# A change to a kernel

A Trainium2 kernel in Tile for eight cores. Each change is traced through the code before it is run; then its result is given, and at the end why.

## The inputs

From the reference program:

~~~python
D_MODEL = 1024
BATCH = 1
SEQ = 1024
DEPTH = 1
CHUNK = 64
N_META = 16
ATTN_HEADS = 8
ATTN_HEAD_DIM = 64
ATTN_WIDTH = ATTN_HEADS * ATTN_HEAD_DIM
Q_BLOCK = 128
SSM_WIDTH = 512
SSM_GROUP = 16
SSM_GROUPS = SSM_WIDTH // SSM_GROUP
SSM_STATE = 64
D_FF = 2816
CONV_WIDTH = 3
RMS_EPS = 1e-6
SPLITS = (ATTN_WIDTH, 2 * ATTN_WIDTH, 3 * ATTN_WIDTH, 3 * ATTN_WIDTH + ATTN_HEADS,
          3 * ATTN_WIDTH + ATTN_HEADS + SSM_WIDTH)
IN_WIDTH = 3 * ATTN_WIDTH + ATTN_HEADS + SSM_WIDTH + 2 * D_MODEL
kernel_name = "hybrid_fox_s5_convffn_meta"
_drawn_inputs = setup_float32
def setup_float32(seed: int = 0) -> dict:
    key = jax.random.key(0)
    ks = jax.random.split(key, 24)
    f32 = jnp.float32
    n = lambda k, shape, s: jax.random.normal(k, shape, f32) * s
    L = DEPTH
    log_dt = jax.random.uniform(ks[13], (L, SSM_GROUPS), f32, math.log(1e-3), math.log(1e-1))
    lam_im = jnp.broadcast_to(math.pi * jnp.arange(SSM_STATE, dtype=f32), (L, SSM_GROUPS, SSM_STATE))
    return {
        "x": jax.random.normal(ks[0], (BATCH, SEQ, D_MODEL), f32),
        "meta_tokens": n(ks[1], (N_META, D_MODEL), 1.0),
        "norm_mix_g": 1.0 + n(ks[2], (L, D_MODEL), 0.02),
        "w_in": n(ks[3], (L, D_MODEL, IN_WIDTH), D_MODEL ** -0.5),
        "b_forget": 2.0 + n(ks[4], (L, ATTN_HEADS), 0.5),
        "w_attn_out": n(ks[5], (L, ATTN_WIDTH, D_MODEL), ATTN_WIDTH ** -0.5),
        "ssm_lambda_re": -0.5 + n(ks[6], (L, SSM_GROUPS, SSM_STATE), 0.01),
        "ssm_lambda_im": lam_im + n(ks[7], (L, SSM_GROUPS, SSM_STATE), 0.01),
        "ssm_b_re": n(ks[8], (L, SSM_GROUPS, SSM_STATE, SSM_GROUP), (2 * SSM_GROUP) ** -0.5),
        "ssm_b_im": n(ks[9], (L, SSM_GROUPS, SSM_STATE, SSM_GROUP), (2 * SSM_GROUP) ** -0.5),
        "ssm_c_re": n(ks[10], (L, SSM_GROUPS, SSM_GROUP, SSM_STATE), SSM_STATE ** -0.5),
        "ssm_c_im": n(ks[11], (L, SSM_GROUPS, SSM_GROUP, SSM_STATE), SSM_STATE ** -0.5),
        "ssm_d": n(ks[12], (L, SSM_WIDTH), 1.0),
        "ssm_log_dt": log_dt,
        "w_glu": n(ks[14], (L, SSM_WIDTH, 2 * D_MODEL), SSM_WIDTH ** -0.5),
        "w_o": n(ks[15], (L, D_MODEL, D_MODEL), D_MODEL ** -0.5),
        "norm_ffn_g": 1.0 + n(ks[16], (L, D_MODEL), 0.02),
        "w_ffn_up": n(ks[17], (L, D_MODEL, 2 * D_FF), D_MODEL ** -0.5),
        "ffn_conv_w": n(ks[18], (L, CONV_WIDTH, 2 * D_FF), CONV_WIDTH ** -0.5),
        "ffn_conv_b": n(ks[19], (L, 2 * D_FF), 0.01),
        "w_ffn_down": n(ks[20], (L, D_FF, D_MODEL), D_FF ** -0.5),
        "norm_final_g": 1.0 + n(ks[21], (D_MODEL,), 0.02),
    }
def setup_float32(seed=0):
    import zlib
    import numpy as np
    out = dict(_drawn_inputs(seed))
    spreads = {}
    factors = {'norm_mix_g': 6.29,
     'ssm_lambda_re': 8.0,
     'ssm_lambda_im': 2.953,
     'ssm_b_re': 4.144,
     'ssm_b_im': 4.179,
     'ssm_c_re': 4.199,
     'ssm_c_im': 4.172,
     'ssm_log_dt': 3.037,
     'norm_ffn_g': 4.012,
     'ffn_conv_b': 8.0,
     'norm_final_g': 2.747}
    for name, (base, spread) in spreads.items():
        noise = np.random.default_rng([zlib.crc32(name.encode()), seed]).standard_normal(out[name].shape)
        drawn = base * np.exp(spread * noise) if base else spread * noise
        out[name] = __import__('jax').numpy.asarray(drawn.astype(out[name].dtype))
    for name, factor in factors.items():
        out[name] = (out[name] * factor).astype(out[name].dtype)
    return out
def setup_inputs():
    return {k: jnp.asarray(v).astype(jnp.bfloat16) for k, v in setup_float32(0).items()}
~~~

## The kernel

This version passes the check below.

~~~python
import math
from concourse import bass, mybir
from concourse.libnrt import PhysicalAddress, get_dma_mask_from_physical, logical_to_physical_core_id
from concourse.masks import make_identity
BF = mybir.dt.bfloat16
F32 = mybir.dt.float32
ACT = mybir.ActivationFunctionType
ALU = mybir.AluOpType
AX = mybir.AxisListType
D = 1024
L = 1040
NM = 16
KT = 8
CH4 = [(0, 272), (272, 256), (528, 256), (784, 256)]
NF = 22
NRING = 11
NRING2 = 11
EPS = 1e-6
MAGIC = 12582912.0
NEG = -1e30
TILES = [(128 * i, min(128, L - 128 * i)) for i in range(9)]
CH = [(0, 512), (512, 512), (1024, 16)]
R3 = [(0, 3), (3, 3), (6, 2)]
DEP = mybir.DependencyInfo(mybir.DependencyClass.Sync, mybir.DependencyReason.DATA)
def _ins(i):
    return getattr(i, 'ins', i)
def input_shard_spec():
    return {}
def kernel(tc, ins, outs):
    nc = tc.nc
    V, S, G, T, SY = nc.vector, nc.scalar, nc.gpsimd, nc.tensor, nc.sync
    pid = nc.partition_id()
    out = outs[0]
    from contextlib import ExitStack
    es = ExitStack()
    with es:
        sb = es.enter_context(tc.tile_pool(name="sb", bufs=1))
        cur = [sb]
        def tl(shape, dt, name, pool=None, **kw):
            return (pool or cur[0]).tile(shape, dt, name=name, **kw)
        kw = dict(allow_slow_non_contiguous=True)
        gx = tl([128, 2, 8, 130], BF, "gx")
        az = tl([128, 8, 130], BF, "az")
        xnT = tl([128, KT, L], BF, "xnT")
        def ovl(ap2, lo, n):
            a = ap2[:, lo : lo + n]
            return bass.AP(a.tensor, a.offset, [list(a.ap[0]), [128, 8], [1, n]])
        def a2a(dst, src, sem, acq):
            inc = cc.remote_dma_broadcast_einops(dst, src, remote_sem=sem, rearrange="R p S f -> S p R f")
            cc.wait_inc(sem, inc, acquire=[acq])
        ms = tc.manual_schedule()
        ms.__enter__()
        ident = tl([128, 128], BF, "ident")
        make_identity(nc, ident[:])
        ones_f = tl([128, 128], F32, "ones_f")
        V.memset(ones_f[:], 1.0)
        ones_b = tl([128, 128], BF, "ones_b")
        V.memset(ones_b[:], 1.0)
        tri = tl([128, 128], F32, "tri")
        G.affine_select(out=tri[:], in_=ones_f[:], pattern=[[1, 128]], compare_op=ALU.is_ge, fill=0.0, base=0, channel_multiplier=-1)
        zer = tl([128, 128], BF, "zer")
        V.memset(zer[:], 0.0)
        msk = tl([128, 128], BF, "msk")
        G.affine_select(out=msk[:], in_=zer[:], pattern=[[-1, 128]], compare_op=ALU.is_ge, fill=NEG, base=0, channel_multiplier=1)
        epsb = tl([128, 1], F32, "epsb")
        V.memset(epsb[:], EPS)
        idx = tl([128, 147], F32, "idx")
        G.iota(idx[:, 0:9], [[1, 9]], base=0, channel_multiplier=0, allow_small_or_imprecise_dtypes=True)
        G.iota(idx[:, 9:139], [[8, 130]], base=0, channel_multiplier=0, allow_small_or_imprecise_dtypes=True)
        G.iota(idx[:, 139:147], [[-1, 8]], base=7, channel_multiplier=0, allow_small_or_imprecise_dtypes=True)
        x = ins["x"][0]
        meta = ins["meta_tokens"]
        gmr = tl([8, 2, 128], BF, "gmr")
        S.dma_start(out=gmr[:, 0], in_=ins["norm_mix_g"].rearrange("o (k p) -> (o k) p", p=128))
        w_in = ins["w_in"][0].rearrange("(k p) n -> p k n", p=128)
        wall = tl([128, KT, 514], BF, "wall")
        V.memset(wall[:, :, 193:194], 0.0)
        SY.dma_start_transpose(out=xnT[:, :, 16:144], in_=x[0:128, :])
        SY.dma_start_transpose(out=xnT[:, :, 0:16], in_=meta[:, :])
        SY.dma_start_transpose(out=xnT[:, :, 144:272], in_=x[128:256, :])
        for lo, hi in ((256, 512), (512, 768), (768, 1024)):
            SY.dma_start_transpose(out=xnT[:, :, 16 + lo : 16 + hi], in_=x[lo:hi, :])
        for dst, base in ((0, 0), (64, 512), (128, 1024), (194, 1544)):
            S.dma_start(out=wall[:, :, dst : dst + 64], in_=w_in[:, :, bass.ds(pid * 64 + base, 64)])
        S.dma_start(out=wall[:, :, 192:193], in_=w_in[:, :, bass.ds(pid + 1536, 1)], **kw)
        lre = tl([128, 2], BF, "lre")
        lim = tl([128, 2], BF, "lim")
        ldt = tl([128, 2], BF, "ldt")
        bre = tl([128, 2, 16], BF, "bre")
        bim = tl([128, 2, 16], BF, "bim")
        cre = tl([32, 2, 64], BF, "cre")
        cim = tl([32, 2, 64], BF, "cim")
        g4 = bass.ds(pid * 4, 4)
        for h in range(2):
            src = ins["ssm_log_dt"][:, g4].rearrange("o (p g) -> o g p", g=2)[:, h, :]
            G.dma_start(out=ldt[64 * h : 64 * h + 64, :], in_=src.to_broadcast([64, 2]), **kw)
        G.dma_start(out=lre[:], in_=ins["ssm_lambda_re"][0, g4, :].rearrange("(p g) n -> (g n) p", g=2), **kw)
        G.dma_start(out=lim[:], in_=ins["ssm_lambda_im"][0, g4, :].rearrange("(p g) n -> (g n) p", g=2), **kw)
        G.dma_start(out=bre[:], in_=ins["ssm_b_re"][0, g4].rearrange("(p g) n c -> (g n) p c", g=2), **kw)
        G.dma_start(out=bim[:], in_=ins["ssm_b_im"][0, g4].rearrange("(p g) n c -> (g n) p c", g=2), **kw)
        for t, nm in ((cre, "ssm_c_re"), (cim, "ssm_c_im")):
            for p in range(2):
                src = ins[nm][0, bass.ds(pid * 4 + 2 * p, 2)].rearrange("g c n -> c g n")
                SY.dma_start(out=t[16 * p : 16 * p + 16], in_=src, **kw)
        bfg = tl([128, 1], BF, "bfg")
        SY.dma_start(out=bfg[:], in_=ins["b_forget"][:, bass.ds(pid, 1)].to_broadcast([128, 1]), **kw)
        dc1 = tl([32, 2], BF, "dc1")
        SY.dma_start(out=dc1[:], in_=ins["ssm_d"][0, bass.ds(pid * 64, 64)].rearrange("(p h) -> h p", p=2), **kw)
        for j in range(2):
            SY.dma_start(
                out=wall[:, :, 258 + 128 * j : 386 + 128 * j],
                in_=w_in[:, :, bass.ds(pid * 128 + 2056 + 1024 * j, 128)],
            )
        ms.__exit__(None, None, None)
        wat = tl([128, 4, D], BF, "wat")
        wgl = tl([128, 4, 2 * D], BF, "wgl")
        wo = tl([128, 8, D], BF, "wo")
        for h in range(2):
            SY.dma_start(out=wgl[:, 2 * h : 2 * h + 2], in_=ins["w_glu"][0, 256 * h : 256 * h + 256].rearrange("(k p) n -> p k n", p=128))
        SY.dma_start(out=wat[:], in_=ins["w_attn_out"][0].rearrange("(k p) n -> p k n", p=128))
        cvr = tl([44, 4, 128], BF, "cvr")
        SY.dma_start(out=cvr[:, 0:3], in_=ins["ffn_conv_w"][0].rearrange("j (f p) -> f j p", p=128))
        SY.dma_start(out=cvr[:, 3], in_=ins["ffn_conv_b"][0].rearrange("(f p) -> f p", p=128))
        SY.dma_start(out=gmr[:, 1], in_=ins["norm_ffn_g"].rearrange("o (k p) -> (o k) p", p=128))
        gl = tl([128, D], BF, "gl")
        SY.dma_start(out=gl[:], in_=ins["norm_final_g"].rearrange("(o d) -> o d", o=1).to_broadcast([128, D]), **kw)
        for h in range(2):
            SY.dma_start(out=wo[:, 4 * h : 4 * h + 4], in_=ins["w_o"][0, 512 * h : 512 * h + 512].rearrange("(k p) n -> p k n", p=128))
        rg = es.enter_context(tc.tile_pool(name="rg", bufs=NRING))
        w_up = ins["w_ffn_up"][0].rearrange("(k p) n -> p k n", p=128)
        sent = []
        def fetch(o, i):
            d = SY.dma_start(out=o, in_=i)
            if len(sent) >= 2:
                tc.add_manual_dep(_ins(d), _ins(sent[-2]).name, DEP)
            sent.append(d)
        order = []
        for g in range(NF // 2):
            order += [("u", g, 0), ("u", g, 1)] + ([("d", g - 1, 0)] if g else [])
        order.append(("d", NF // 2 - 1, 0))
        wt = {}
        def load(key, pool, name):
            kind, g, h = key
            w = wt[key] = pool.tile([128, 2048], BF, name=name)
            if kind == "u":
                fetch(w[:].rearrange("p (k n) -> p k n", k=KT), w_up[:, :, 2816 * h + 256 * g : 2816 * h + 256 * g + 256])
            else:
                fetch(w[:].rearrange("p (t n) -> p t n", t=2), ins["w_ffn_down"][0, 256 * g : 256 * g + 256, :].rearrange("(t p) n -> p t n", p=128))
        for key in order[0:NRING]:
            load(key, rg, "rg")
        psA = tc.tile_pool(name="psA", bufs=2, space=bass.MemoryType.PSUM)
        ps = psA.__enter__()
        def two():
            return ps.tile([128, 2, 512], F32, name="two")
        turn = [0]
        def one(dt=F32, w=512):
            turn[0] ^= 1
            return ps.tile([128, w], dt, name="pa" if turn[0] else "pb", bufs=1)
        def other(dt=F32, w=512):
            return ps.tile([128, w], dt, name="other")
        tm_cm = tc.tile_pool(name="tm", bufs=1)
        tm = tm_cm.__enter__()
        cur[0] = tm
        ms = tc.manual_schedule()
        ms.__enter__()
        def flat(t):
            return t[:].rearrange("a b c -> a (b c)")
        def bc(col, n):
            return col.unsqueeze(2).to_broadcast([col.shape[0], 2, n])
        NI = 147
        f2 = [128, 2]
        gmf = tl([128, KT, 2], BF, "gmf")
        lr, li, dt, aa, th, thn, u1, qa, qb, den, qre, qim = (
            tl(f2, F32, n) for n in "lr li dt aa th thn u1 qa qb den qre qim".split()
        )
        mag = tl([128, 2, NI], F32, "mag")
        ang = tl([128, 2, 2, NI], F32, "ang")
        angn = tl([128, 2, 2, NI], F32, "angn")
        sn = tl([128, 2, 2, NI], F32, "sn")
        sink = sn[:, 0, :, 9:139]
        cosk = sn[:, 1, :, 9:139]
        pw = tl([128, 2, 2, 17], F32, "pw")
        npw = tl([128, 2, 2, 17], F32, "npw")
        v1 = pw[:, 0, :, 1]
        bm = tl([128, 2, 2, 2, 16], F32, "bm")
        bmb = tl([128, 2, 2, 32], BF, "bmb")
        cm = tl([128, 2, 2, 2, 16], F32, "cm")
        tb = tl([128, 2, 2, 16], F32, "tb")
        cl = tl([128, 2, 2, 12, 32], BF, "cl")
        bv = tl([128, 2, 2, 8, 32], BF, "bv")
        tt1 = tl([128, 2, 9, 32], F32, "tt1")
        tt2 = tl([128, 2, 9, 32], F32, "tt2")
        q1 = tl([128, L], BF, "q1")
        k1 = tl([128, L], BF, "k1")
        q2 = tl([128, L], BF, "q2")
        k2 = tl([128, L], BF, "k2")
        rsB = tl([128, 1056], F32, "rsB")
        rsT = tl([32, 1056], F32, "rsT")
        rs = tl([128, 9], F32, "rs")
        va = tl([128, 9, 64], BF, "va")
        zf = tl([128, 9], F32, "zf")
        lf = tl([128, 9], F32, "lf")
        l1 = tl([128, 9], F32, "l1")
        bff = tl([128, 1], F32, "bff")
        rsU = tl([128, 260], F32, "rsU")
        ub = tl([128, 2, 260], BF, "ub")
        gt = tl([128, 2, L], BF, "gt")
        azs = tl([128, L], BF, "azs")
        w1 = tl([128, 2, 2, 2, 128], BF, "w1")
        w3 = tl([128, 2, 2, 128], BF, "w3")
        dcf = tl([128, 2], F32, "dcf")
        dgm = tl([128, 2, 128], BF, "dgm")
        st = tl([128, 2, 2, 131], BF, "st")
        xs = tl([128, 2, 260], F32, "xs")
        ya, yb, sa, sbt = (tl([128, 2, 130], F32, n) for n in "ya yb sa sbt".split())
        m1, m2, m3, m4 = ang[:, 0, :, 0:130], ang[:, 1, :, 0:130], angn[:, 0, :, 0:130], angn[:, 1, :, 0:130]
        inc_ = tl([128, 10], F32, "inc_")
        ncum = tl([128, 9], F32, "ncum")
        sp = tl([128, 9, 3], BF, "sp")
        nm = tl([128, 10], F32, "nm")
        dmy = tl([128, 1], F32, "dmy")
        dena = tl([128, 10], F32, "dena")
        xlT = sb.tile([128, 8, 130], BF, name="xlT")
        for t, v in ((rs, 1.0), (zf, 0.0), (bm, 0.0), (cm, 0.0)):
            V.memset(t[:], v)
        V.memset(cl[:, :, :, 0:3, :], 0.0)
        V.memset(rsB[0:32, L:1056], 1.0)
        V.memset(inc_[:, 0:1], 0.0)
        V.memset(st[:, :, :, 0:1], 0.0)
        V.memset(q1[64:67, :], 1.0)
        def gain(eng, lo, hi):
            eng.tensor_tensor(wall[:, :, lo:hi], wall[:, :, lo:hi], gmf[:, :, 1:2].to_broadcast([128, KT, hi - lo]), ALU.mult)
        sqs = {}
        def square(c, eng):
            c0, n = CH4[c]
            sqs[c] = tm.tile([128, KT, 272], BF, name="sq", bufs=2)
            a = xnT[:, :, c0 : c0 + n]
            if eng is S:
                S.activation(sqs[c][:, :, 0:n], a, ACT.Square)
            else:
                V.tensor_tensor(sqs[c][:, :, 0:n], a, a, ALU.mult)
        pqs = []
        def proj(c):
            c0, n = CH4[c]
            if c % 2 == 0:
                pqs.append(two())
            pq = pqs[-1][:, c % 2, 0:n]
            for k in range(KT):
                T.matmul(pq, lhsT=wall[:, k, 0:128], rhs=xnT[:, k, c0 : c0 + n], start=(k == 0), stop=(k == KT - 1))
        def ssq(c):
            c0, n = CH4[c]
            pn = (one, other)[c % 2]()
            for k in range(KT):
                T.matmul(pn[:, 0:n], lhsT=ones_b[:], rhs=sqs[c][:, k, 0:n], start=(k == 0), stop=(k == KT - 1))
            S.activation(rsB[:, c0 : c0 + n], pn[:, 0:n], ACT.Abs_reciprocal_sqrt, scale=1.0 / D, bias=epsb[:])
        def rcol(c):
            c0, n = CH4[c]
            a, e = (c0 + 31) // 32 * 32, (c0 + n + 31) // 32 * 32
            if c == 3:
                e = 1024
                V.transpose(rsT[:, 1024:1056], rsB[0:32, 1024:1056])
            V.transpose(rsT[:, a:e], rsB[0:32, a:e])
        qks = {}
        def qmul(c):
            c0, n = CH4[c]
            qks[c] = tm.tile([128, 272], F32, name="qk", bufs=4)
            V.tensor_tensor(qks[c][:, 0:n], pqs[c // 2][:, c % 2, 0:n], rsB[:, c0 : c0 + n], ALU.mult)
        def qcopy(c):
            c0, n = CH4[c]
            S.copy(q1[0:64, c0 : c0 + n], qks[c][0:64, 0:n])
            S.copy(k2[0:64, c0 : c0 + n], qks[c][64:128, 0:n])
        def qsplit(c, eng):
            c0, n = CH4[c]
            sl = slice(c0, c0 + n)
            eng.tensor_tensor(q2[0:64, sl], qks[c][0:64, 0:n], q1[0:64, sl], ALU.subtract)
            eng.tensor_copy(k2[64:128, sl], k2[0:64, sl])
            eng.tensor_tensor(k2[64:128, sl], qks[c][64:128, 0:n], k2[64:128, sl], ALU.subtract)
            eng.tensor_copy(k1[0:64, sl], k2[0:64, sl])
            eng.tensor_copy(q2[64:128, sl], q1[0:64, sl])
        def cpx(dst, m, a, pa, b, pb):
            A = a.rearrange("z p h c -> z p (h c)").unsqueeze(2).to_broadcast([128, 2, m, 32])
            B = b.rearrange("z p h c -> z p (h c)").unsqueeze(2).to_broadcast([128, 2, m, 32])
            G.tensor_tensor(tt1[:, :, 0:m, :], A, pa.unsqueeze(3).to_broadcast([128, 2, m, 32]), ALU.mult)
            G.tensor_tensor(tt2[:, :, 0:m, :], B, pb.unsqueeze(3).to_broadcast([128, 2, m, 32]), ALU.mult)
            G.tensor_tensor(dst, tt1[:, :, 0:m, :], tt2[:, :, 0:m, :], ALU.add)
        gq = []
        def gate_mm(j, c):
            c0, n = CH4[c]
            pg = ps.tile([128, 512], F32, name="pb", bufs=1)
            for k in range(KT):
                T.matmul(pg[:, 0:n], lhsT=wall[:, k, 258 + 128 * j : 386 + 128 * j], rhs=xnT[:, k, c0 : c0 + n], start=(k == 0), stop=(k == KT - 1))
            gq.append((j, c, pg))
        gss = {}
        def gate_mul(i):
            j, c, pg = gq[i]
            c0, n = CH4[c]
            gs = gss[i] = tm.tile([128, 272], F32, name="gs", bufs=2)
            V.tensor_tensor(gs[:, 0:n], pg[:, 0:n], rsB[:, c0 : c0 + n], ALU.mult)
        def gate_act(i):
            j, c, pg = gq[i]
            c0, n = CH4[c]
            S.activation(gt[:, j, c0 : c0 + n], gss[i][:, 0:n], ACT.Tanh, scale=0.5)
        pt = one(BF, 1024)
        T.transpose(pt[:, 0:8], gmr[:, 0], ident[0:8, 0:8])
        V.tensor_scalar(gmf[:, :, 0], pt[:, 0:8], 0.125, None, ALU.mult)
        V.tensor_copy(gmf[:, :, 1], pt[:, 0:8])
        S.activation(dt[:], ldt[:], ACT.Exp)
        wqk = wall[:, :, 0:128].rearrange("a k (h c) -> a k h c", h=2)
        V.tensor_tensor(wqk, wqk, gmf[:].unsqueeze(3).to_broadcast([128, KT, 2, 64]), ALU.mult)
        V.tensor_copy(lr[:], lre[:])
        V.tensor_copy(li[:], lim[:])
        V.tensor_tensor(aa[:], lr[:], dt[:], ALU.mult)
        V.scalar_tensor_tensor(th[:], li[:], 1.0 / (2.0 * math.pi), dt[:], ALU.mult, ALU.mult)
        V.tensor_scalar(thn[:], th[:], MAGIC, MAGIC, ALU.add, ALU.subtract)
        V.tensor_tensor(th[:], th[:], thn[:], ALU.subtract)
        for p in range(2):
            S.activation(mag[:, p, :], idx[:], ACT.Exp, scale=aa[:, p : p + 1])
        S.activation(dmy[:], epsb[:], ACT.Sin)
        square(0, V)
        proj(0)
        for p in range(2):
            for q in range(2):
                V.tensor_scalar(ang[:, q, p, :], idx[:], th[:, p : p + 1], 0.25 * q, ALU.mult, ALU.add)
        V.tensor_scalar(angn[:], ang[:], MAGIC, MAGIC, ALU.add, ALU.subtract)
        V.tensor_tensor(ang[:], ang[:], angn[:], ALU.subtract)
        S.activation(sn[:], ang[:], ACT.Sin, scale=6.283185)
        ssq(0)
        square(1, V)
        proj(1)
        V.tensor_tensor(qa[:], lr[:], lr[:], ALU.mult)
        V.tensor_tensor(qb[:], li[:], li[:], ALU.mult)
        V.tensor_tensor(den[:], qa[:], qb[:], ALU.add)
        V.reciprocal(den[:], den[:])
        gain(V, 128, 258)
        for q in range(2):
            G.tensor_tensor(pw[:, q, :, 0:9], mag[:, :, 0:9], sn[:, q, :, 0:9], ALU.mult)
            G.tensor_tensor(pw[:, q, :, 9:17], mag[:, :, 139:147], sn[:, q, :, 139:147], ALU.mult)
        G.tensor_scalar(npw[:], pw[:], -1.0, None, ALU.mult)
        V.tensor_scalar(u1[:], pw[:, 1, :, 1], -1.0, None, ALU.add)
        V.tensor_tensor(qa[:], u1[:], lr[:], ALU.mult)
        V.tensor_tensor(qb[:], v1, li[:], ALU.mult)
        V.tensor_tensor(qa[:], qa[:], qb[:], ALU.add)
        V.tensor_tensor(qre[:], qa[:], den[:], ALU.mult)
        V.tensor_tensor(qb[:], u1[:], li[:], ALU.mult)
        V.tensor_tensor(qa[:], v1, lr[:], ALU.mult)
        V.tensor_tensor(qa[:], qa[:], qb[:], ALU.subtract)
        V.tensor_tensor(qim[:], qa[:], den[:], ALU.mult)
        for q, (b0, b1, op) in enumerate(((bre, bim, ALU.subtract), (bim, bre, ALU.add))):
            V.tensor_tensor(tb[:, 0], b0[:], bc(qre[:], 16), ALU.mult)
            V.tensor_tensor(tb[:, 1], b1[:], bc(qim[:], 16), ALU.mult)
            for h in range(2):
                hs = slice(64 * h, 64 * h + 64)
                V.tensor_tensor(bm[hs, q, :, h, :], tb[hs, 0], tb[hs, 1], op)
        square(2, S)
        ssq(1)
        square(3, V)
        proj(2)
        for q, t in enumerate((cre, cim)):
            pt = (one, other)[q](BF, 1024)
            T.transpose(pt[:, 0:32], t[:].rearrange("a g n -> a (g n)"), ident[0:32, 0:32])
            for h in range(2):
                hs = slice(64 * h, 64 * h + 64)
                (S.copy if q else V.tensor_copy)(cm[hs, q, :, h, :], pt[hs, 0:32].rearrange("a (p c) -> a p c", p=2))
        ssq(2)
        proj(3)
        ssq(3)
        S.activation(l1[:, 0:1], epsb[:], ACT.Softplus)
        cpx(bv[:, 0], 8, bm[:, 0], pw[:, 1, :, 9:17], bm[:, 1], npw[:, 0, :, 9:17])
        cpx(bv[:, 1], 8, bm[:, 0], pw[:, 0, :, 9:17], bm[:, 1], pw[:, 1, :, 9:17])
        for i in range(4):
            G.tensor_copy(dcf[32 * i : 32 * i + 32], dc1[:])
        for p in range(2):
            G.tensor_scalar(dgm[:, p], ident[:], dcf[:, p : p + 1], None, ALU.mult)
        G.memset(az[0:1, 0, 0:1], 0.0)
        cc_cm = tc.collective(replica_groups=[list(range(8))], sems=3, shared_outs=[gx[:], az[:]])
        cc = cc_cm.__enter__()
        sems = list(cc.sems)
        pvs = []
        for t0, nt, mk in ((0, 5, one), (5, 4, other)):
            pv = mk()
            for i in range(t0, t0 + nt):
                p0, n = TILES[i]
                o = pv[0:n, 65 * (i - t0) : 65 * (i - t0) + 65]
                for k in range(KT):
                    T.matmul(o, lhsT=xnT[:, k, p0 : p0 + n], rhs=wall[:, k, 128:193], start=(k == 0), stop=(k == KT - 1))
            pvs.append((t0, nt, pv))
        vparts = []
        for t0, nt, pv in pvs:
            pvv = pv[:, 0 : 65 * nt].rearrange("a (c e) -> a c e", e=65)
            for n, a, b in ((128, 0, nt if t0 == 0 else 3),) + (((16, 3, 4),) if t0 else ()):
                vparts.append((n, pvv[0:n, a:b], slice(t0 + a, t0 + b), b - a))
        V.tensor_copy(bff[:], bfg[:])
        for c in range(4):
            rcol(c)
            qmul(c)
        for j in range(4):
            V.tensor_copy(rs[32 * j : 32 * j + 32, 0:8], rsT[:, 32 * j : 1024 : 128])
        V.tensor_copy(rs[0:16, 8:9], rsT[0:16, 1024:1025])
        for n, pz, ts, w in vparts:
            V.tensor_tensor(zf[0:n, ts], pz[:, :, 64], rs[0:n, ts], ALU.mult)
        V.tensor_scalar(zf[:], zf[:], bff[:], None, ALU.add)
        qcopy(0)
        S.activation(l1[:], zf[:], ACT.Softplus, scale=-1.0)
        for c in range(1, 4):
            qcopy(c)
        S.activation(dmy[:], epsb[:], ACT.Exp)
        for j in range(4):
            S.copy(rsU[32 * j : 32 * j + 32, :], rsB[32 * j : 32 * j + 32, j:L:4])
        gain(V, 258, 386)
        gain(G, 386, 514)
        cpx(cl[:, 0, :, 3:12, :], 9, cm[:, 0], pw[:, 1, :, 0:9], cm[:, 1], npw[:, 0, :, 0:9])
        qsplit(2, G)
        V.memset(zf[:], 0.0)
        V.tensor_scalar(zf[:, 0:8], l1[:, 0:8], -1.0, None, ALU.mult)
        V.tensor_scalar(zf[0:16, 8:9], l1[0:16, 8:9], -1.0, None, ALU.mult)
        qsplit(0, V)
        pu = ps.tile([128, 2, 512], F32, name="two")
        def umm(p):
            for k in range(KT):
                for j in range(4):
                    T.matmul(
                        pu[32 * j : 32 * j + 32, p, 0:260],
                        lhsT=wall[:, k, 194 + 32 * p : 226 + 32 * p],
                        rhs=xnT[:, k, j::4],
                        start=(k == 0),
                        stop=(k == KT - 1),
                        tile_position=(0, 32 * j),
                    )
        umm(0)
        pk = one()
        T.matmul(pk[:, 0:9], lhsT=tri[:], rhs=zf[:], start=True, stop=True)
        T.matmul(pk[:, 16:25], lhsT=ones_f[:], rhs=zf[:], start=True, stop=True)
        umm(1)
        V.tensor_tensor_scan(inc_[:, 1:10], ones_f[:, 0:9], pk[:, 16:25], 0.0, ALU.mult, ALU.add)
        V.scalar_tensor_tensor(ncum[:], inc_[:, 0:9], -1.0, pk[:, 0:9], ALU.mult, ALU.subtract)
        V.tensor_copy(sp[:, :, 0], ncum[:])
        for n, pz, ts, w in vparts[:1]:
            V.tensor_tensor(va[0:n, ts, :], pz[:, :, 0:64], rs[0:n, ts].unsqueeze(2).to_broadcast([n, w, 64]), ALU.mult)
        V.tensor_tensor(ncum[:], ncum[:], sp[:, :, 0], ALU.subtract)
        V.tensor_copy(sp[:, :, 1], ncum[:])
        for n, pz, ts, w in vparts[1:]:
            V.tensor_tensor(va[0:n, ts, :], pz[:, :, 0:64], rs[0:n, ts].unsqueeze(2).to_broadcast([n, w, 64]), ALU.mult)
        V.tensor_tensor(ncum[:], ncum[:], sp[:, :, 1], ALU.subtract)
        V.tensor_copy(sp[:, :, 2], ncum[:])
        V.tensor_tensor(ub[:], pu[:, 0:2, 0:260], rsU[:].unsqueeze(1).to_broadcast([128, 2, 260]), ALU.mult)
        V.tensor_copy(bmb[:].rearrange("a q p c -> a (q p c)"), bm[:].rearrange("a q p h c -> a (q p h c)"))
        pt = one(BF, 1024)
        for q in range(2):
            for p in range(2):
                for b in range(2):
                    o = 128 * (4 * q + 2 * p + b)
                    T.transpose(pt[:, o : o + 128], bv[:, q, p, 4 * b : 4 * b + 4, :].rearrange("a s c -> a (s c)"), ident[:])
        pr = two()
        px8 = one()
        prs = []
        for lo, tiles, o in ((0, range(0, 4), pr[:, 0]), (512, range(4, 8), pr[:, 1]), (1024, range(8, 9), px8[:])):
            for i in tiles:
                p0, n = TILES[i]
                T.matmul(o[64:67, p0 - lo : p0 - lo + n], lhsT=sp[0:n, i, :], rhs=ident[0:n, 0:n], start=True, stop=True)
            prs.append((lo, min(512, L - lo), o))
        for q, (lo, w, o) in enumerate(prs):
            S.copy(k1[64:67, lo : lo + w], o[64:67, 0:w])
        Ss, Ps, PTs, Os = {}, {}, {}, {}
        def scores(i):
            p0, n = TILES[i]
            w = p0 + n
            wt_ = min(w, 1024)
            pS = two()
            pX = None
            segs = [(flat(pS), c0, min(wt_, c0 + 512), 0) for c0 in range(0, wt_, 512)]
            if w > 1024:
                pX = ps.tile([128, 512], F32, name="pb", bufs=1)
                segs.append((pX, 1024, w, 1024))
            qs = slice(p0, w)
            for pt_, c0, c1, off in segs:
                dg = c1 == w
                o = pt_[0:n, c0 - off : c1 - off]
                T.matmul(o, lhsT=q2[:, qs], rhs=k2[:, c0:c1], start=True, stop=False)
                T.matmul(o, lhsT=q1[0:67, qs], rhs=k1[0:67, c0:c1], start=False, stop=not dg)
                if dg:
                    T.matmul(pt_[0:n, p0 - off : w - off], lhsT=ident[0:n, 0:n], rhs=msk[0:n, 0:n], start=False, stop=True)
            Ss[i] = (pS, pX, n, w, wt_)
        def mx(i):
            pS, pX, n, w, wt_ = Ss[i]
            a = nm[0:n, i : i + 1]
            V.tensor_reduce(a, flat(pS)[0:n, 0:wt_], AX.X, ALU.max, negate=True)
            if pX is not None:
                V.tensor_reduce(nm[0:n, 9:10], pX[0:n, 0 : w - 1024], AX.X, ALU.max, negate=True)
                V.tensor_tensor(a, a, nm[0:n, 9:10], ALU.min)
        def ex(i):
            pS, pX, n, w, wt_ = Ss[i]
            a = nm[0:n, i : i + 1]
            P = Ps[i] = tm.tile([128, L], BF, name="P", bufs=3)
            S.activation(P[0:n, 0:wt_], flat(pS)[0:n, 0:wt_], ACT.Exp, bias=a, accum_out=dena[0:n, i : i + 1])
            if pX is not None:
                S.activation(P[0:n, 1024:w], pX[0:n, 0 : w - 1024], ACT.Exp, bias=a, accum_out=dena[0:n, 9:10])
        def rec(i):
            n, w = Ss[i][2], Ss[i][3]
            d = dena[0:n, i : i + 1]
            if w > 1024:
                V.tensor_tensor(d, d, dena[0:n, 9:10], ALU.add)
            V.reciprocal(d, d)
        def tr(i):
            n = TILES[i][1]
            pT = ps.tile([128, 1024], BF, name="pa", bufs=1)
            for j in range(i + 1):
                k0, kn = TILES[j]
                T.transpose(pT[0:kn, n * j : n * j + n], Ps[i][0:n, k0 : k0 + kn], ident[0:n, 0:n])
            PT = PTs[i] = tm.tile([128, 1024], BF, name="PT", bufs=3)
            nb = min(i + 1, 8)
            S.copy(PT[:, 0 : n * nb], pT[:, 0 : n * nb])
            if i == 8:
                S.copy(PT[0:16, 128:144], pT[0:16, 128:144])
        def pv_(i):
            p0, n = TILES[i]
            pO = other()
            for j in range(i + 1):
                kn = TILES[j][1]
                T.matmul(pO[0:n, 0:64], lhsT=PTs[i][0:kn, n * j : n * j + n], rhs=va[0:kn, j, :], start=(j == 0), stop=(j == i))
            rec(i)
            Os[i] = tm.tile([128, 64], BF, name="ao", bufs=3)
            V.tensor_scalar(Os[i][0:n, :], pO[0:n, 0:64], dena[0:n, i : i + 1], 2.0, ALU.mult, ALU.mult)
        def tr2(i):
            p0, n = TILES[i]
            pO = other(BF, 1024)
            T.transpose(pO[0:64, 0:n], Os[i][0:n, :], ident[0:n, 0:n])
            V.tensor_copy(azs[0:64, p0 : p0 + n], pO[0:64, 0:n])
        def s5_px():
            for q in range(2):
                px = other()
                for p in range(2):
                    for b in range(2):
                        T.matmul(px[:, 130 * p : 130 * p + 130], lhsT=w1[:, q, p, b, :], rhs=ub[:, p, b::2], start=(b == 0), stop=(b == 1))
                S.copy(xs[:, q], px[:, 0:260])
        def s5_rot1():
            xre = xs[:, 0].rearrange("a (p k) -> a p k", p=2)
            xim = xs[:, 1].rearrange("a (p k) -> a p k", p=2)
            G.tensor_tensor(m1[:], xre, cosk, ALU.mult)
            G.tensor_tensor(m2[:], xim, sink, ALU.mult)
            G.tensor_tensor(ya[:], m1[:], m2[:], ALU.add)
            V.tensor_tensor(m3[:], xim, cosk, ALU.mult)
            V.tensor_tensor(m4[:], xre, sink, ALU.mult)
            V.tensor_tensor(yb[:], m3[:], m4[:], ALU.subtract)
        def s5_scan():
            for p in range(2):
                rho = mag[:, p, 8:9].to_broadcast([128, 130])
                V.tensor_tensor_scan(sa[:, p, :], rho, ya[:, p, :], 0.0, ALU.mult, ALU.add)
                V.tensor_tensor_scan(sbt[:, p, :], rho, yb[:, p, :], 0.0, ALU.mult, ALU.add)
            G.tensor_tensor(m1[:], sa[:], cosk, ALU.mult)
            G.tensor_tensor(m2[:], sbt[:], sink, ALU.mult)
            G.tensor_tensor(st[:, 0, :, 1:131], m1[:], m2[:], ALU.subtract)
            V.tensor_tensor(m3[:], sa[:], sink, ALU.mult)
            V.tensor_tensor(m4[:], sbt[:], cosk, ALU.mult)
            V.tensor_tensor(st[:, 1, :, 1:131], m3[:], m4[:], ALU.add)
        def s5_w3():
            p3 = other()
            for p in range(2):
                for d in range(2):
                    o = 128 * (2 * p + d)
                    if d == 0:
                        T.matmul(p3[:, o : o + 128], lhsT=ident[:], rhs=dgm[:, p, :], start=True, stop=False)
                    for q in range(2):
                        for i in range(4):
                            m0 = 3 + 4 * d - i
                            T.matmul(
                                p3[32 * i : 32 * i + 32, o : o + 128],
                                lhsT=bmb[:, q, p, :],
                                rhs=cl[:, q, p, m0 : m0 + 4, :].rearrange("a s c -> a (s c)"),
                                start=(q == 0 and d == 1),
                                stop=(q == 1),
                                tile_position=(0, 32 * i),
                            )
            S.copy(w3[:].rearrange("a p d c -> a (p d c)"), p3[:])
        yraw = []
        def s5_y(b3, nq):
                if not yraw:
                    yraw.append(tm.tile([128, 1088], F32, name="sq", bufs=2))
                py = other()
                for qi in range(b3, b3 + nq):
                    b, j = qi // 4, qi % 4
                    js = slice(32 * j, 32 * j + 32)
                    for q in range(2):
                        for p in range(2):
                            T.matmul(
                                py[64 + 32 * p : 96 + 32 * p, 130 * (qi - b3) : 130 * (qi - b3) + 130],
                                lhsT=cl[:, q, p, 4 + 4 * b + j, :], rhs=st[:, q, p, 0:130], start=(q == 0), stop=False, tile_position=(0, 64 + 32 * p),
                            )
                    for b2 in range(b + 1):
                        for p in range(2):
                            T.matmul(
                                py[64 + 32 * p : 96 + 32 * p, 130 * (qi - b3) : 130 * (qi - b3) + 130],
                                lhsT=w3[:, p, b - b2, js], rhs=ub[:, p, b2::2], start=False, stop=(b2 == b), tile_position=(0, 64 + 32 * p),
                            )
                return lambda: V.tensor_copy(yraw[0][64:128, 130 * b3 : 130 * (b3 + nq)], py[64:128, 0 : 130 * nq])
        NT = 9
        ok = lambda i: 0 <= i < NT
        gates = [(0, 2), (0, 3), (1, 0), (1, 1), (1, 2), (1, 3)]
        S.copy(w1[:].rearrange("a q p b m -> a (q p b m)"), pt[:])
        seq = [1, 0, 3, 4, 5, 6, 7, 8, 2]
        def at(f, t):
            if 0 <= t < NT:
                f(seq[t])
        scores(seq[0])
        mx(seq[0])
        ex(seq[0])
        gate_mm(0, 0)
        s5_px()
        scores(seq[1])
        mx(seq[1])
        gate_mul(0)
        gate_act(0)
        qsplit(1, V)
        gate_mm(0, 1)
        s5_rot1()
        cpx(cl[:, 1, :, 3:12, :], 9, cm[:, 0], npw[:, 0, :, 0:9], cm[:, 1], npw[:, 1, :, 0:9])
        qsplit(3, G)
        late = []
        def warm(n):
            w = ps.tile([128, 512], F32, name="pb", bufs=1)
            for i in range(n):
                T.matmul(w[:], lhsT=ident[:], rhs=wgl[:, 0, 0:512], start=True, stop=True)
        for t in range(NT + 3):
            if t > 0:
                at(ex, t)
            if t == 8:
                S.activation(dmy[:], epsb[:], ACT.Gelu_apprx_tanh)
            if t < 7:
                gate_mul(t + 1)
                gate_act(t + 1)
            if t > 0:
                at(scores, t + 1)
                at(mx, t + 1)
            for f in late:
                f()
            late = []
            if t < 6:
                gate_mm(*gates[t])
            at(tr, t - 1)
            if t in (8, 9):
                warm(1)
            at(pv_, t - 2)
            if t in (9, 10):
                warm(1)
            at(tr2, t - 3)
            if t == 11:
                warm(4)
            if t == 1:
                s5_scan()
                G.tensor_copy(xlT[:], xnT[:, :, bass.ds(pid * 128 + 14, 130)])
            if t == 3:
                s5_w3()
            if 4 <= t < 7:
                late.append(s5_y(*R3[t - 4]))
            if t == 7:
                inc = 0
                for j in range(2):
                    inc += cc.remote_dma_broadcast_einops(gx[:, j], ovl(gt[:, j], 14, 130), remote_sem=sems[0], rearrange="R p S f -> S p R f")
                cc.wait_inc(sems[0], inc, acquire=[gx[:]])
            if t == 9:
                S.activation(azs[64:128, :].rearrange("a (k q) -> a q k", q=8), yraw[0][64:128, 0:L].rearrange("a (q k) -> a q k", q=8), ACT.Gelu_apprx_tanh)
        a2a(az[64:128], ovl(azs[64:128, :], 14, 130), sems[1], az[64:128])
        a2a(az[0:64], ovl(azs[0:64, :], 14, 130), sems[2], az[0:64])
        cc_cm.__exit__(None, None, None)
        ms.__exit__(None, None, None)
        tm_cm.__exit__(None, None, None)
        psA.__exit__(None, None, None)
        cur[0] = es.enter_context(tc.tile_pool(name="lt", bufs=1, reuse_waits="tile"))
        fp = es.enter_context(tc.tile_pool(name="fp", bufs=3, reuse_waits="tile"))
        psB = es.enter_context(tc.tile_pool(name="psB", bufs=6, space=bass.MemoryType.PSUM, reuse_waits="tile"))
        def one(dt=F32, w=512):
            return psB.tile([128, w], dt, name="o")
        r2p = es.enter_context(tc.tile_pool(name="r2", bufs=NRING2, reuse_waits="tile"))
        ms = tc.manual_schedule()
        ms.__enter__()
        aa2 = tl([128, 4, 130], BF, "aa2")
        zz2 = tl([128, 4, 130], BF, "zz2")
        V.tensor_copy(zz2[0:64], az[64:128, 0::2, :])
        V.tensor_copy(zz2[64:128], az[64:128, 1::2, :])
        V.tensor_copy(aa2[0:64], az[0:64, 0::2, :])
        got = V.tensor_copy(aa2[64:128], az[0:64, 1::2, :])
        sent = [got, got]
        for key in order[NRING : NRING + NRING2]:
            load(key, r2p, "r2")
        rest = list(order[NRING + NRING2 :])
        def more(n):
            for i in range(n):
                if rest:
                    load(rest.pop(0), rg, "rg")
        mg = tl([128, 8, 130], BF, "mg")
        dm = tl([128, 4], F32, "dm")
        for m in range(8):
            pb = one()
            for half in (1, 0):
                for r in range(4):
                    c0 = D * half + 128 * m
                    T.matmul(pb[:, 130 + 130 * half : 260 + 130 * half], lhsT=wgl[:, r, c0 : c0 + 128], rhs=zz2[:, r, :], start=(r == 0), stop=(r == 3))
            for r in range(4):
                T.matmul(pb[:, 0:130], lhsT=wat[:, r, 128 * m : 128 * m + 128], rhs=aa2[:, r, :], start=(r == 0), stop=(r == 3))
            t3 = fp.tile([128, 130], BF, name="t3")
            ta = fp.tile([128, 130], F32, name="ta")
            tb2 = fp.tile([128, 130], F32, name="tb2")
            S.activation(t3[:], pb[:, 260:390], ACT.Tanh, scale=0.5)
            V.scalar_tensor_tensor(tb2[:], t3[:], 1.0, pb[:, 130:260], ALU.add, ALU.mult)
            V.scalar_tensor_tensor(ta[:], gx[:, 0, m, :], 1.0, pb[:, 0:130], ALU.add, ALU.mult)
            V.scalar_tensor_tensor(tb2[:], gx[:, 1, m, :], 1.0, tb2[:], ALU.add, ALU.mult)
            (G if m < 6 else V).tensor_tensor(mg[:, m, :], tb2[:], ta[:], ALU.add)
        S.activation(dm[:, 0:1], t3[:, 0:1], ACT.Abs_reciprocal_sqrt, scale=0.0, bias=epsb[:])
        cvf = tl([128, 4, 44], F32, "cvf")
        gff = tl([128, KT], F32, "gff")
        pt = one(BF, 1024)
        for j in range(4):
            T.transpose(pt[:, 44 * j : 44 * j + 44], cvr[:, j], ident[0:44, 0:44])
        T.transpose(pt[:, 176:184], gmr[:, 1], ident[0:8, 0:8])
        V.tensor_copy(cvf[:], pt[:, 0:176].rearrange("a (j f) -> a j f", j=4))
        V.tensor_copy(gff[:], pt[:, 176:184])
        h2 = tl([128, 8, 130], F32, "h2")
        sq = tl([128, 8, 130], BF, "sq2")
        hg = tl([128, 8, 130], BF, "hg")
        r2 = tl([128, 130], F32, "r2")
        xn2 = tl([128, 8, 130], BF, "xn2")
        hhi = tl([128, 8, 128], BF, "hhi")
        hlo = tl([128, 8, 128], BF, "hlo")
        pbs = {}
        def wo_mm(m, ks):
            if m not in pbs:
                pbs[m] = one()
            for k in ks:
                T.matmul(pbs[m][:, 0:130], lhsT=wo[:, k, 128 * m : 128 * m + 128], rhs=mg[:, k, :], start=(k == 0), stop=(k == KT - 1))
        def wo_out(m):
            V.scalar_tensor_tensor(h2[:, m, :], pbs[m][:, 0:130], 0.25, xlT[:, m, :], ALU.mult, ALU.add)
            S.activation(sq[:, m, :], h2[:, m, :], ACT.Square)
            S.copy(hhi[:, m, :], h2[:, m, 2:130])
            for j in [m - 1] + [m] * (m == 7):
                if j >= 0:
                    V.tensor_scalar(hg[:, j, :], h2[:, j, :], gff[:, j : j + 1], None, ALU.mult)
        for m in range(4):
            wo_mm(m, range(6))
        for m in range(4):
            wo_mm(m, (6, 7))
            wo_out(m)
        pn = one()
        def ssq2(m):
            T.matmul(pn[:, 0:130], lhsT=ones_b[:], rhs=sq[:, m, :], start=(m == 0), stop=(m == KT - 1))
        for m in range(4, 8):
            wo_mm(m, range(8))
            wo_out(m)
            ssq2(m - 4)
        for j in (0, 4):
            G.tensor_tensor(hlo[:, j : j + 4], h2[:, j : j + 4, 2:130], hhi[:, j : j + 4], ALU.subtract)
        og = wo
        cc = es.enter_context(tc.collective(replica_groups=[list(range(8))], sems=4, shared_outs=[og[:]]))
        sems = list(cc.sems)
        py = [psB.tile([128, 512], F32, name=f"py{c}", bufs=1) for c in range(2)]
        at = tl([128, NF, 128], BF, "at")
        NE = 3
        ups, sgs, cvs = {}, {}, {}
        def up(f, ks=range(KT), hs=(1, 0)):
            cs = slice(128 * (f % 2), 128 * (f % 2) + 128)
            if f not in ups:
                ups[f] = one()
            rhs = hg if f < NE else xn2
            for h in hs:
                w = wt["u", f // 2, h][:].rearrange("p (k n) -> p k n", k=KT)
                for k in ks:
                    T.matmul(ups[f][:, 130 * h : 130 * h + 130], lhsT=w[:, k, cs], rhs=rhs[:, k, :], start=(k == 0), stop=(k == KT - 1))
        def unit(f):
            u = fp.tile([128, 260], F32, name="un")
            V.tensor_tensor(
                u[:].rearrange("p (h n) -> p h n", h=2), ups[f][:, 0:260].rearrange("p (h n) -> p h n", h=2),
                r2[:].unsqueeze(1).to_broadcast([128, 2, 130]), ALU.mult,
            )
            ups[f] = u
        def conv(f):
            for h in (1, 0):
                o = ups[f][:, 130 * h : 130 * h + 130]
                fi = 22 * h + f
                c = cvs[f, h] = fp.tile([128, 128], F32, name=f"cv{h}")
                S.activation(c[:], o[:, 2:130], ACT.Identity, scale=cvf[:, 2, fi : fi + 1], bias=cvf[:, 3, fi : fi + 1])
            for j in (1, 0):
                for h in (1, 0):
                    fi = 22 * h + f
                    c = cvs[f, h]
                    V.scalar_tensor_tensor(c[:], ups[f][:, 130 * h + j : 130 * h + j + 128], cvf[:, j, fi : fi + 1], c[:], ALU.mult, ALU.add)
        def silu(f):
            sgs[f] = fp.tile([128, 128], F32, name="sg")
            S.activation(sgs[f][:], cvs[f, 1][:], ACT.Silu)
        def glu(f):
            V.tensor_tensor(at[:, f], sgs[f][:], cvs[f, 0][:], ALU.mult)
        def down(f):
            rw = wt["d", f // 2, 0][:].rearrange("p (t n) -> p t n", t=2)
            for c in range(2):
                T.matmul(py[c][:], lhsT=at[:, f], rhs=rw[:, f % 2, 512 * c : 512 * c + 512], start=False, stop=(f == NF - 1))
        up(0, hs=(1,))
        for m in range(4, 8):
            ssq2(m)
        S.activation(r2[:], pn[:, 0:130], ACT.Abs_reciprocal_sqrt, scale=1.0 / D, bias=epsb[:])
        S.activation(dm[:, 1:2], r2[:, 0:1], ACT.Silu)
        up(0, hs=(0,))
        up(1)
        up(2)
        def norm2(k):
            V.scalar_tensor_tensor(xn2[:, k, :], h2[:, k, :], gff[:, k : k + 1], r2[:], ALU.mult, ALU.mult)
        for k in range(4):
            norm2(k)
        unit(0)
        for k in range(4, 8):
            norm2(k)
        unit(1)
        conv(0)
        unit(2)
        conv(1)
        silu(0)
        glu(0)
        more(2)
        LAG = 5
        for f in range(2, NF + LAG):
            if NE <= f < NF:
                up(f)
                if f % 2:
                    more(2)
            if f < NF - 1:
                conv(f)
                silu(f - 1)
                glu(f - 1)
            if f == NF - 1:
                silu(f - 1)
                glu(f - 1)
                conv(f)
                silu(f)
                glu(f)
                S.activation(dm[:, 2:3], sgs[f][:, 0:1], ACT.Abs_reciprocal_sqrt, scale=0.0, bias=epsb[:])
            if f == 4:
                for m in range(8):
                    o = py[m // 4][:, 128 * (m % 4) : 128 * (m % 4) + 128]
                    T.matmul(o, lhsT=hhi[:, m, :], rhs=ident[:], start=(m % 4 == 0), stop=False)
                    T.matmul(o, lhsT=hlo[:, m, :], rhs=ident[:], start=False, stop=False)
            if f >= LAG:
                down(f - LAG)
                if (f - LAG) % 2:
                    more(1)
        fs = tl([128, 3], F32, "fs")
        fj = flat(hg)
        yg = flat(h2)
        def gmul(c):
            V.tensor_tensor(yg[:, 512 * c : 512 * c + 512], py[c][:], gl[:, 512 * c : 512 * c + 512], ALU.mult)
        def fsq(c):
            S.activation(fj[:, 512 * c : 512 * c + 512], py[c][:], ACT.Square, scale=1.0 / 32.0, accum_out=fs[:, c : c + 1])
        gmul(1)
        fsq(0)
        fsq(1)
        V.tensor_scalar(fs[:, 0:1], fs[:, 0:1], EPS, None, ALU.add)
        gmul(0)
        fr = fs[:, 2:3]
        S.activation(fr, fs[:, 1:2], ACT.Abs_reciprocal_sqrt, bias=fs[:, 0:1])
        CUT = 640
        V.tensor_scalar(og[:, 0, 0:CUT], yg[:, 0:CUT], fr, None, ALU.mult)
        S.activation(og[:, 0, CUT:D], yg[:, CUT:D], ACT.Copy, scale=fr)
        ms.__exit__(None, None, None)
        for arm in tc.SwitchCoreId([mybir.EngineType.Pool]):
            def path(rank):
                me, to = (logical_to_physical_core_id(arm.logical - arm.logical % 8 + r, arm.node_id_4, trn_type="TRN2") for r in (rank, 0))
                mask = get_dma_mask_from_physical(me, to)
                return PhysicalAddress.from_phys(to), mask, mask.bit_count()
            rank = arm.logical % 8
            to, mask, _ = path(rank)
            if rank:
                for c in range(2):
                    cs = slice(512 * c, 512 * c + 512)
                    cc.remote_dma(og[:, rank, cs], og[:, 0, cs], remote_sem=sems[2 * (rank // 4) + c], pid=to.pnc, routing_id=to.rid, dma_engine_mask=mask)
            else:
                cc.wait_entry_barrier(synchronizes=[og[:, 1:8]])
                for i in range(4):
                    h, c = i // 2, i % 2
                    inc = sum(path(r)[2] for r in range(max(4 * h, 1), 4 * h + 4))
                    cc.wait_inc(sems[i], inc, acquire=[og[:, max(4 * h, 1) : 4 * h + 4, 512 * c : 512 * c + 512]])
        outr = out[0].rearrange("(r p) d -> p r d", p=128)
        SY.dma_start(out=outr[:, 0], in_=og[:, 0])
        for h, c in ((0, 0), (1, 0), (0, 1), (1, 1)):
            r, cs = slice(max(4 * h, 1), 4 * h + 4), slice(512 * c, 512 * c + 512)
            SY.dma_start(out=outr[:, r, cs], in_=og[:, r, cs])
~~~

## The check

Each version is built for the chip and then run in the instruction-level simulator with its race detector on. The run must end, and the outputs must be finite and agree with the reference within bounds. A version can fail by a data race, a semaphore race, a deadlock, NaN or inf, wrong values, a read of memory that it has not written, or a refusal by the build. The simulator fills memory that was never written with NaN and refuses most reads of bytes that still belong to an earlier tile. Tile gives a tile its slot at its first write; tiles of one tag take their slots in the order in which the code first writes them, while other ready work may be reordered; a deadlock over slots is found when the kernel is built.

## Change 1, to the kernel above

~~~diff
--- before.py
+++ after.py
@@ -508,9 +508,10 @@
                 T.transpose(pT[0:kn, n * j : n * j + n], Ps[i][0:n, k0 : k0 + kn], ident[0:n, 0:n])
             PT = PTs[i] = tm.tile([128, 1024], BF, name="PT", bufs=3)
             nb = min(i + 1, 8)
-            S.copy(PT[:, 0 : n * nb], pT[:, 0 : n * nb])
+            cp = V.tensor_copy if i in seq[7:] else S.copy
+            cp(PT[:, 0 : n * nb], pT[:, 0 : n * nb])
             if i == 8:
-                S.copy(PT[0:16, 128:144], pT[0:16, 128:144])
+                cp(PT[0:16, 128:144], pT[0:16, 128:144])
         def pv_(i):
             p0, n = TILES[i]
             pO = other()
@@ -546,6 +547,7 @@
                 rho = mag[:, p, 8:9].to_broadcast([128, 130])
                 V.tensor_tensor_scan(sa[:, p, :], rho, ya[:, p, :], 0.0, ALU.mult, ALU.add)
                 V.tensor_tensor_scan(sbt[:, p, :], rho, yb[:, p, :], 0.0, ALU.mult, ALU.add)
+        def s5_rot2():
             G.tensor_tensor(m1[:], sa[:], cosk, ALU.mult)
             G.tensor_tensor(m2[:], sbt[:], sink, ALU.mult)
             G.tensor_tensor(st[:, 0, :, 1:131], m1[:], m2[:], ALU.subtract)
@@ -609,12 +611,13 @@
         mx(seq[1])
         gate_mul(0)
         gate_act(0)
+        gate_mm(0, 1)
         qsplit(1, V)
-        gate_mm(0, 1)
+        gate_mul(1)
+        gate_act(1)
         s5_rot1()
         cpx(cl[:, 1, :, 3:12, :], 9, cm[:, 0], npw[:, 0, :, 0:9], cm[:, 1], npw[:, 1, :, 0:9])
         qsplit(3, G)
-        late = []
         def warm(n):
             w = ps.tile([128, 512], F32, name="pb", bufs=1)
             for i in range(n):
@@ -624,15 +627,22 @@
                 at(ex, t)
             if t == 8:
                 S.activation(dmy[:], epsb[:], ACT.Gelu_apprx_tanh)
-            if t < 7:
+            if t == 6:
                 gate_mul(t + 1)
                 gate_act(t + 1)
             if t > 0:
                 at(scores, t + 1)
                 at(mx, t + 1)
-            for f in late:
-                f()
-            late = []
+                if t < 6:
+                    gate_mul(t + 1)
+                    gate_act(t + 1)
+            if t == 1:
+                s5_scan()
+                G.tensor_copy(xlT[:], xnT[:, :, bass.ds(pid * 128 + 14, 130)])
+            if t == 2:
+                s5_rot2()
+            if 5 <= t < 8:
+                s5_y(*R3[t - 5])()
             if t < 6:
                 gate_mm(*gates[t])
             at(tr, t - 1)
@@ -644,13 +654,8 @@
             at(tr2, t - 3)
             if t == 11:
                 warm(4)
-            if t == 1:
-                s5_scan()
-                G.tensor_copy(xlT[:], xnT[:, :, bass.ds(pid * 128 + 14, 130)])
             if t == 3:
                 s5_w3()
-            if 4 <= t < 7:
-                late.append(s5_y(*R3[t - 4]))
             if t == 7:
                 inc = 0
                 for j in range(2):
~~~

### Trace

1. Hunks in order.
   - `tr`: the PT evacuation goes through `cp`, which is `V.tensor_copy` for `i in seq[7:]` and `S.copy` otherwise. It touches PSUM tag `pa` and SBUF tag `PT`.
   - `s5_scan` is cut in two: the six rotations into `st` become `s5_rot2`. It touches `sa`, `sbt`, `m1`..`m4`, `st`.
   - Before the loop: `gate_mm(0, 1)` precedes `qsplit(1, V)`; `gate_mul(1)` and `gate_act(1)` are added; `late = []` goes. It touches tags `pb` and `gs`, and `gt`.
   - Loop head: gate trips move behind `scores`/`mx` for t=1..5 and stay in front at t=6; the `late` loop goes; `s5_scan`, the `xlT` copy, `s5_rot2` and `s5_y` are placed before `gate_mm`. It touches tags `pb`, `other`, `sq`.
   - Loop tail: the old `s5_scan`/`xlT` and `late.append` lines go.

2. First hunk, names and indices. Is `seq` bound when `tr` runs? `tr` is only called through `at(tr, t - 1)`, after `seq = [1, 0, 3, 4, 5, 6, 7, 8, 2]`. So `seq[7:]` is [8, 2], and those two tiles go to VectorE at t=8 and t=9.
   - i=8: n=16, nb=8, so the main copy is `PT[:, 0:128]` from `pT[:, 0:128]`. Transposes j=0..7 each have kn=128 and fill 16 columns, so all 128 partitions are written. The tail copy is partitions 0:16, columns 128:144, written by j=8 with kn=16.
   - i=2: n=128, nb=3, columns 0:384, written by j=0..2.
   
   No unwritten byte is read.

3. Is the operand legal? It is a bf16 read of PSUM by VectorE into bf16 SBUF. The Trainium skill's PSUM page lets VectorE read any dtype at a multiple of its element size; the 4-byte rule concerns writes into PSUM. One PSUM input, SBUF output, all starting at partition 0. Legal.

4. Does VectorE wait for itself there? At t=8 its order is: `cp` for tile 8, then `rec` and the scale of `pv_(seq[6])`, then the `tr2(seq[5])` copy. `cp` needs the transposes, which need `P` of tile 8 from `ex` at t=7. `ex` needs `nm` from `mx(8)`, issued at t=6. Every producer stands earlier in the code. At t=9, `cp` for tile 2 needs `ex(2)` at t=8 and `mx(2)` at t=7. The `pa` slot for tile 2 waits for tile 8's two copies, both earlier on VectorE. PT slots: bufs=3, and tile 8's PT takes the slot of seq[4]'s, read by `pv_` at t=6. No backward edge.

5. Second hunk: are `sa` and `sbt` complete and `m1`..`m4` free when `s5_rot2` runs at t=2? `s5_scan` at t=1 writes both p halves of both tiles. `m1`..`m4` are views of `ang`/`angn`; after `s5_rot1` nobody else writes them, since the `cpx` calls use `tt1`/`tt2`. `cosk` and `sink` are views of `sn`, written once by the Sin activation. The rotation writes `st[:, 0, :, 1:131]` on GpSimd and `st[:, 1, :, 1:131]` on VectorE; column 0 was zeroed in setup. Cross-engine reads of `sa` are tile accesses, for which Tile generates the semaphores.

6. When is `st` first read? `s5_w3` at t=3 reads `bmb`, `cl`, `dgm`, not `st`. The first `s5_y` is at t=5, reading `st[:, q, p, 0:130]`; `s5_rot2` is at t=2. `w3` comes from t=3 and `cl[:, 1]` from before the loop. All precede.

7. Third hunk, tag `pb` (one bank, bufs=1). Does any new tile need the slot before the last reader has been issued?
   - `gate_mm(0,0)` makes gq[0]; `gate_mul(0)` reads it; `gate_mm(0,1)` makes gq[1] in the freed slot; `gate_mul(1)` follows `qsplit(1, V)`.
   - t=0: no gate trip; `gate_mm(0,2)` makes gq[2], waiting on `gate_mul(1)`, already issued.
   - t=1: `scores(3)`, `mx(3)`, `gate_mul(2)`, `gate_act(2)`, then `gate_mm(0,3)` makes gq[3].
   - t=5: `scores(7)`; w=1024, so `if w > 1024` is false and no `pX` is taken. Then `gate_mul(6)`, then `gate_mm(1,3)` makes gq[7].
   - t=6: `gate_mul(7)` runs first, then `scores(8)` takes `pb` for `pX` (w=1040).
   
   This t=6 exception is what matters: with the gate trip after `scores(8)` the slot would be held by an unread gq[7]. The line `if t == 6:` placed before `at(scores, t + 1)` closes it. Indices 0..7 are each multiplied exactly once.

8. `pX` of tile 8 is read by `mx(8)` at t=6 and `ex(8)` at t=7; the first `warm(1)` is at t=8. The slot is free by program order. Tag `gs` has bufs=2: index 1 takes the second slot, and index 2 waits for `gate_act(0)`, issued long before.

9. Do the scores still find their splits? Tile 3 covers columns 0..512, chunks 0 and 1 (272..528). `qsplit(1, V)` still stands ahead of `scores(3)` at t=1. Swapping it with `gate_mm(0, 1)` shares no tile: the one touches `q2`, `k1`, `k2`, the other `wall`, `xnT`, PSUM. The gate columns of `wall` were scaled before by `gain`.

10. Fourth hunk, `s5_y` at t=5, 6, 7 with R3 = (0,3), (3,3), (6,2). Does calling the returned lambda at once strand an `other` slot? Each call takes one `other` tile and copies it on VectorE immediately; then `pv_` takes the next and `tr2` the next. With two slots, each new tile waits for the one two before it, whose VectorE reader is already issued. At t=5: `s5_y`'s tile waits on `pv_`'s tile of t=4, read by the `Os` scale; `tr2`'s tile waits on `s5_y`'s, read by the copy. `s5_w3` at t=3 takes its `other` after `tr2` and `S.copy` drains it. No cycle.

11. Accumulation bits in `py`: groups p=0 and p=1 are open together but sit at partitions 64..95 and 96..127, different quadrants. Within one quadrant qi=0 ends with `stop` before qi=1 starts; the PSUM page says a start clears bits, not data, so earlier columns survive. Widths are 390, 390, 260, under 512.

12. `yraw` covers 0:390, 390:780, 780:1040, the last at t=7; Gelu at t=9 reads `[64:128, 0:1040]`. Its tag `sq` has its previous tiles read by `ssq` far earlier. No use of `late` is left. The `xlT` copy keeps t=1.

13. The t=7 broadcast reads `gt`, columns 14 through 1039, both j. The last writer, `gate_act(7)`, is at t=6, as the send needs. Semaphores and increments are untouched.

14. Weighing: no step left an open fault. The riskiest new access is the single `pb` bank shared by the delayed gates and `scores(8)`; `if t == 6: gate_mul(t + 1)` ahead of the scores closes it. Values are the same apart from the engine of three copies. The forecast is a pass.

Verdict before the run: it passes the check (chance of passing: 93 in 100).

### Result

The version passed the check.

## Why change 1 passed

A near version deadlocked:

~~~text
concourse.bass_interp.DeadlockException: Deadlock detected!
Tile pb_996 (needed by I-1001, InstMatmult from kernel.py::478) is waiting for a slot of tag 'pb' (without tag= or offset=, a tile's tag is its name) of pool 'psA' (bufs=1); all of that tag's slots are held by pb_963.
If the tiles on a line above must be live at the same time, raise bufs= for their tag or give some of them another tag.
Core 0, ins I-1002, InstMatmult from kernel.py::479 deadlocked waiting for instruction I-1001, InstMatmult from kernel.py::478 to start in instruction I-1002
[cut]
~~~

From that version to this one:

~~~diff
--- before.py
+++ after.py
@@ -628,8 +628,11 @@
             if t == 8:
                 S.activation(dmy[:], epsb[:], ACT.Gelu_apprx_tanh)
+            if t == 6:
+                gate_mul(t + 1)
+                gate_act(t + 1)
             if t > 0:
                 at(scores, t + 1)
                 at(mx, t + 1)
-                if t < 7:
+                if t < 6:
                     gate_mul(t + 1)
                     gate_act(t + 1)
~~~

The tightest place is PSUM tag `pb`, a single bank declared with `bufs=1`. Both `gate_mm` and the `pX` tile of `scores` use it. `scores` takes `pX` only when `w > 1024`: tile 7 has w = 1024 and takes none, while tile 8 has w = 1040 and takes one, at t=6. At t=5 `gate_mm(1, 3)` has just put the last gate tile into `pb`, and only `gate_mul(7)` reads it. The printed `if t == 6:` block runs `gate_mul(t + 1)` before `at(scores, t + 1)`, so the bank is free when `pX` asks for it.

In the near version `if t < 7` left that read behind `at(mx, t + 1)`. `scores(8)` needed the slot; `gate_mul(7)` would free it, but stood on VectorE behind `mx(8)`, which needed `scores(8)`. The message says this: `pb_996`, needed by I-1001, waits while `pb_963` holds all of tag `pb`. The message does not name the tiles by role, but the code does: counted back from line 508 of the first hunk, line 478 is the first matmul of `scores`, whose only `pb` tile is `pX`, and the `pb` tile made before it is the last gate tile.

The rules come from the code (`bufs=1`, in-order VectorE work) and the message. The `if t == 6:` block and the bound `t < 6` together move only the t=6 trip.

The trace in hindsight. The forecast was right. Step 7 decided it: it counted the gate tiles 0 to 7, found that tile 8 alone takes `pX`, and named the deadlock the near version met. The pass settles, for the simulator, the open doubts in step 4 (VectorE evacuating PT for tiles 8 and 2), step 6 (`st` complete before the first `s5_y` at t=5) and step 10 (the `other` slots with the copy issued at once). No step rested on left-out lines. Timing on the chip was not run.

To carry over. When reads of a `bufs=1` PSUM tile are moved behind other work on an in-order engine, check each trip for a second user of that tag, above all one taken only under a condition such as `w > 1024`.
